# A change to a kernel

A Trainium2 kernel in Tile. Each change is traced through the code before it is run; then its result is given, and at the end why.

## The inputs

From the reference program:

~~~python
D_MODEL = 1024
BATCH = 1
SEQ = 512
DEPTH = 2
CHUNK = 64
QBLK = 128
POOL_WIDTH = D_MODEL
POOL_GROUPS = 4
POOL_GROUP = POOL_WIDTH // POOL_GROUPS
POOL_WINDOWS = (2, 4, 8, 16)
DIFF_QK_DIM = 128
DIFF_V_DIM = 2 * DIFF_QK_DIM
DIFF_HEADS = D_MODEL // DIFF_V_DIM
DIFF_QK_WIDTH = DIFF_HEADS * 2 * DIFF_QK_DIM
DIFF_V_WIDTH = DIFF_HEADS * DIFF_V_DIM
ROT_DIM = DIFF_QK_DIM // 4
ROPE_THETA = 500000.0
N_BRANCHES = 2
IN_WIDTH = POOL_WIDTH + 2 * DIFF_QK_WIDTH + DIFF_V_WIDTH + N_BRANCHES * D_MODEL
FFN_HIDDEN = -(-8 * D_MODEL // (3 * 256)) * 256
NORM_EPS = 1e-6
kernel_name = "hybrid_pool_diffattn_gated_block"
_drawn_inputs = setup_inputs
def setup_inputs(seed: int = 0) -> dict:
    key = jax.random.key(seed)
    ks = jax.random.split(key, 16)
    f32 = jnp.float32
    nrm = lambda k, shp, std: jax.random.normal(k, shp, f32) * std
    return {
        "x": jax.random.normal(ks[0], (BATCH, SEQ, D_MODEL), f32),
        "norm1_g": 1.0 + nrm(ks[1], (DEPTH, D_MODEL), 0.02),
        "w_in": nrm(ks[2], (DEPTH, D_MODEL, IN_WIDTH), D_MODEL ** -0.5),
        "q_norm_g": 1.0 + nrm(ks[3], (DEPTH, DIFF_QK_DIM), 0.02),
        "k_norm_g": 1.0 + nrm(ks[4], (DEPTH, DIFF_QK_DIM), 0.02),
        "lam_q1": nrm(ks[5], (DEPTH, DIFF_QK_DIM), 0.1),
        "lam_k1": nrm(ks[6], (DEPTH, DIFF_QK_DIM), 0.1),
        "lam_q2": nrm(ks[7], (DEPTH, DIFF_QK_DIM), 0.1),
        "lam_k2": nrm(ks[8], (DEPTH, DIFF_QK_DIM), 0.1),
        "subln_g": 1.0 + nrm(ks[9], (DEPTH, DIFF_V_DIM), 0.02),
        "pool_w": nrm(ks[10], (DEPTH, POOL_GROUPS, POOL_GROUP, POOL_GROUP), POOL_GROUP ** -0.5),
        "pool_scale": 1.0 + nrm(ks[11], (DEPTH, POOL_WIDTH), 0.02),
        "w_out": nrm(ks[12], (DEPTH, D_MODEL, D_MODEL), D_MODEL ** -0.5),
        "norm2_g": 1.0 + nrm(ks[13], (DEPTH, D_MODEL), 0.02),
        "w_ffn_in": nrm(ks[14], (DEPTH, D_MODEL, 2 * FFN_HIDDEN), D_MODEL ** -0.5),
        "w_ffn_out": nrm(ks[15], (DEPTH, FFN_HIDDEN, D_MODEL), FFN_HIDDEN ** -0.5),
    }
def setup_inputs(seed=0):
    import zlib
    import numpy as np
    out = dict(_drawn_inputs(seed))
    spreads = {}
    factors = {'q_norm_g': 6.743,
     'k_norm_g': 6.864,
     'lam_k2': 4.866,
     'subln_g': 5.255,
     'pool_scale': 4.975,
     'norm2_g': 3.154}
    for name, (base, spread) in spreads.items():
        noise = np.random.default_rng([zlib.crc32(name.encode()), seed]).standard_normal(out[name].shape)
        drawn = base * np.exp(spread * noise) if base else spread * noise
        out[name] = __import__('jax').numpy.asarray(drawn.astype(out[name].dtype))
    for name, factor in factors.items():
        out[name] = (out[name] * factor).astype(out[name].dtype)
    return out
~~~

## The kernel

This version passes the check below. Parts that the changes do not touch are left out, as marked.

~~~python
import heapq
import math
from contextlib import ExitStack
import concourse.bass as bass
import concourse.tile as tile
from concourse import mybir
from concourse.masks import make_identity
from concourse._compat import with_exitstack
F32 = mybir.dt.float32
F32R = mybir.dt.float32r
BF16 = mybir.dt.bfloat16
AF = mybir.ActivationFunctionType
ALU = mybir.AluOpType
AX = mybir.AxisListType
PSUM = bass.MemoryType.PSUM
P = 128
D = 1024
S = 512
L = 2
NT = S // P
KD = D // P
QK = 128
VD = 256
CHUNK = 64
ROT = 32
HALF = ROT // 2
THETA = 500000.0
FF = 2816
EPS = 1e-6
WINDOWS = (2, 4, 8, 16)
MASKED = -3.0e38
RAWS, SPLITS = 7, 6
WARM = 8
GROUPS = (0, 4, 8, 12, 16)
PRODUCTS = (1, 4, 5, 6, 2, 7, 3)
LOADS = {1: (0, 0), 4: (1, 4), 5: (1, 0), 2: (0, 4)}
UNITS = {(0, 2): [(-1, 0)], (0, 7): [(-1, 1)], (0, 3): [(-1, 2)], (1, 1): [(-1, 3)],
         (1, 7): [(0, 0)], (1, 3): [(0, 1)], (2, 1): [(0, 2)], (2, 4): [(0, 3)],
         (2, 7): [(1, 0)], (2, 3): [(1, 1)], (3, 1): [(1, 2)], (3, 4): [(1, 3)],
         (3, 7): [(2, 0)], (3, 3): [(2, 1)], (4, 1): [(2, 2)], (4, 7): [(2, 3)]}
ODD = 20
HIDDEN_AT = {ODD: ("m",), 0: ("mj", "u"), 4: ("pr", "m"), 8: ("mj", "u"), 12: ("pr", "m"), 16: ("mj", "u")}
R_QG, R_LAM = 0, 256
ORDER = (3, 2, 1, 0)
SCORE_WAIT, PROB_WAIT, AV_WAIT, NORM_WAIT, MERGE_WAIT = 33600, 25200, 11400, 15000, 15000
QK_AWAY, SCORE_AWAY, PROB_AWAY, AV_AWAY, MERGE_AWAY = 28000, 26000, 32000, 18000, 24000
NORMED, ROTATED, JOINED, GATED, SUMMED, GATE = 7200, 2400, 2400, 4800, 9600, 2400
HIDDEN_DELAYS = (26000, 28000), (8000, 14000)
def weight_plan():
    plan = []
    def block(name, layer, cols, k0=0, k1=KD):
        for k in range(k0, k1, 2):
            plan.append((name, layer, (k, k + 1), cols))
    def span(*parts):
        return [c for a, n in parts for c in range(a, a + n)]
    def qk(j):
        return span((1024 + 256 * j, 256), (2048 + 256 * j, 256))
    def vg(j):
        return span((3072 + 256 * j, 256), (5120 + 256 * j, 256))
    def ug(j):
        return span((256 * j, 256), (4096 + 256 * j, 256))
    def gate_up(f):
        return span((P * f, 256), (FF + P * f, 256))
    for layer in range(L):
        for i, j in enumerate(ORDER):
            block("w_in", layer, qk(j))
            if i >= 2:
                for cb in range(2):
                    k = 2 * ORDER[i - 2]
                    block("w_out", layer, span((512 * cb, 512)), k, k + 2)
            block("w_in", layer, vg(j))
            if i:
                block("w_in", layer, ug(ORDER[i - 1]))
        block("w_in", layer, ug(ORDER[3]))
        ks = [2 * j + a for j in ORDER[2:] for a in range(2)]
        for d in range(4):
            plan.append(("w_out", layer, ks, span((P * d, P), (P * (d + 4), P))))
        for k in range(4):
            plan.append(("w_ffn_in", layer, (k, k + 4), gate_up(ODD)))
        def out(f0, pairs):
            for i in pairs:
                plan.append(("w_ffn_out", layer, range(f0, f0 + 4), span((256 * i, 256))))
        def quarter(f0, side, k0, h):
            plan.append(("w_ffn_in", layer, (k0 + 2 * h, k0 + 2 * h + 1), gate_up(f0 + 2 * side)))
        for g, f0 in enumerate(GROUPS):
            for n in PRODUCTS:
                for h in range(2 if n in LOADS else 0):
                    quarter(f0, *LOADS[n], h)
                for source, i in UNITS.get((g, n), ()):
                    if source < 0:
                        if not i % 2:
                            block("w_ffn_out", layer, span((256 * i, 512)), ODD, ODD + 2)
                    else:
                        out(GROUPS[source], (i,))
        out(GROUPS[-2], range(4))
        out(GROUPS[-1], range(4))
    return plan
# ... lines 98 to 108 left out
):
    nc = tc.nc
    const = ctx.enter_context(tc.tile_pool(name="const", bufs=1))
    sb = ctx.enter_context(tc.tile_pool(name="sb", bufs=1))
    ps = ctx.enter_context(tc.tile_pool(name="ps", bufs=1, space=PSUM))
    hbm = ctx.enter_context(tc.tile_pool(name="hbm", bufs=1, space=bass.MemoryType.DRAM))
    def mm_ps():
        return ps.tile([P, 512], F32, name="mm", tag="mm", bufs=8)
    s_ps = tr_ps = mm_ps
    const.tile([P, 32], F32, name="pad")
    ident = const.tile([P, P], F32, name="ident")
    tab = const.tile([P, 2 * NT * ROT + 4 * 16], F32, name="tab")
    mhalf = const.tile([P, 4], F32, name="mhalf")
    scale = const.tile([P, 3 * L * KD + 4 * L], F32, name="scale")
    lam_tile = const.tile([P, 3 * L], F32, name="lam")
    neglam = [lam_tile[:, i:i + 1] for i in range(L)]
    l2s = [lam_tile[:, L + 2 * i:L + 2 * i + 2] for i in range(L)]
    cos_t = tab[:, :NT * ROT].rearrange("p (t r) -> p t r", t=NT)
    sin_t = tab[:, NT * ROT:2 * NT * ROT].rearrange("p (t r) -> p t r", t=NT)
    inv_t = tab[:, 2 * NT * ROT:].rearrange("p (j c) -> p j c", j=4)
    for tag, width, bufs in (("ss", 1, 4), ("r", 4, 4), ("ss4", 4, 4), ("st", 2, 4), ("mx", 2, 4), ("rc", 2, 4), ("sso", 1, 4),
                             ("head", 16, 2), ("stats", 24, 2)):
        sb.tile([P, width], F32, name=tag, tag=tag, bufs=bufs)
    sb.tile([P, 4, 4, ROT], F32, name="m12", tag="m12")
    halves = [sb.tile([P, 2, S], F32, name=f"res{i}", tag=f"res{i}") for i in range(KD // 2)]
    res = [halves[d // 2][:, d % 2, :] for d in range(KD)]
    lams = [sb.tile([P, 2, 2, QK], F32, name="lv", tag="up", bufs=2) for i in range(L)]
    sb.tile([P, 16 + S], F32, name="us", tag="us", bufs=2)
    def spread(row):
        return row.partition_broadcast(P)
    rotary, rms_rows = {}, {}
    def gain_column(layer, i):
        k = 3 * L * KD + 4 * layer + i
        return scale[:, k:k + 1]
    def head_gains(layer):
        g = sb.tile([P, 2, S], F32, name="hg", tag="hg")
        rms_rows[layer] = g[:, 1, :]
        cs, sn = rotary[layer] = [g[:, 0, i * VD:(i + 1) * VD].rearrange("p (a t r) -> p a t r", a=2, t=NT) for i in range(2)]
        row = sb.tile([P, 2, ROT], F32, name="gr", tag="m12")
        for a in range(2):
            nc.sync.dma_start(row[:, a, :], spread(rows[layer][R_QG + QK * a:R_QG + QK * a + ROT]))
        for a in range(2):
            def times(to, table, gains):
                nc.gpsimd.tensor_tensor(to, table, gains.unsqueeze(1).broadcast_to(list(table.shape)), op=ALU.mult)
# ... lines 153 to 158 left out
    def lambdas():
        for layer in range(L):
            lam_init = 0.8 - 0.6 * math.exp(-0.3 * layer)
            lv, nl = lams[layer], neglam[layer]
            lp = sb.tile([P, 2, QK], F32, name="lp", tag="qn", bufs=3)
            nc.vector.tensor_mul(lp, lv[:, :, 0, :], lv[:, :, 1, :])
            l2 = l2s[layer]
            nc.vector.tensor_reduce(l2, lp, axis=AX.X, op=ALU.add)
            nc.scalar.activation(l2, l2, AF.Exp)
            nc.vector.tensor_sub(nl, l2[:, 1:2], l2[:, 0:1])
            nc.vector.tensor_scalar_add(nl, nl, -lam_init)
    plan = weight_plan()
    at = [0]
    transfers = []
    def split(hi, lo, src):
        return nc.scalar.copy(hi, src), nc.vector.tensor_sub(lo, src, hi.bitcast(F32))
    def split_half(hi, lo, src):
        half = nc.scalar.activation(hi, src, AF.Copy, scale=0.5)
        return half, nc.vector.scalar_tensor_tensor(lo, src, 0.5, hi.bitcast(F32), op0=ALU.mult, op1=ALU.subtract)
    def loaded():
        i = at[0]
        at[0] += 1
        raw = sb.tile([P, 2, 512], F32, name="raw", tag="raw", bufs=RAWS)
        transfers.append(nc.sync.dma_start(raw.rearrange("p a b -> p (a b)"), wts[i]))
        return raw, i
    made = [None, None]
    def parts(raw, piece_no=None):
        hi = sb.tile([P, 2, 512], F32R, name="whi", tag="whi", bufs=SPLITS)
        lo = sb.tile([P, 2, 512], F32R, name="wlo", tag="wlo", bufs=SPLITS)
        if piece_no is None:
            made[:] = split(hi, lo, raw)
        else:
            nc.scalar.copy(hi, raw)
            made[0] = nc.scalar.activation(lo, raw, AF.Copy, scale=-1.0)
            nc.gpsimd.dma_start(lo.rearrange("p a b -> p (a b)"), wts[piece_no], accum_op=ALU.add)
        return hi, lo
    def rows_of(pair, n=2):
        hi, lo = (x.rearrange("p a b -> p (a b)").rearrange("p (k c) -> p k c", k=n) for x in pair)
        return [(hi[:, k, :], lo[:, k, :]) for k in range(n)]
    def piece(n=2, by_dma=False):
        raw, i = loaded()
        return rows_of(parts(raw, i if by_dma else None), n)
    def wblock(n):
        return [pair for _ in range(n // 2) for pair in piece()]
    clock = [0]
    waiting = []
    count = [0]
    running = [False]
    def later(delay, what):
        heapq.heappush(waiting, (clock[0] + delay, count[0], what))
        count[0] += 1
    def after(delay, what):
        if delay:
            later(delay, what)
        else:
            what()
    def run_due(done=None):
        if running[0]:
            return
        running[0] = True
        while waiting and (waiting[0][0] <= clock[0] if done is None else not done()):
            heapq.heappop(waiting)[2]()
        running[0] = False
        assert done is None or done()
    chain = [None]
    def chained():
        return tc.issue_after(chain[0].ins) if chain[0] is not None else ExitStack()
    def three(acc, a, b, start, stop):
        (ah, al), (bh, bl) = a, b
        check = dict(skip_group_check=True)
        nc.tensor.matmul(acc, lhsT=ah, rhs=bh, start=start, stop=False, **check)
        nc.tensor.matmul(acc, lhsT=ah, rhs=bl, start=False, stop=False, **check)
        last = nc.tensor.matmul(acc, lhsT=al, rhs=bh, start=False, stop=stop, **check)
        clock[0] += 3 * 512
        return last
    def in_turn(acc, pairs, start=True, stop=True):
        for i, (a, b) in enumerate(pairs):
            run_due()
            with chained() if not i else ExitStack():
                last = three(acc, a, b, start and not i, stop and i == len(pairs) - 1)
        chain[0] = last
    def product(acc, pairs):
        n = len(pairs)
        for i, ((ah, al), (bh, bl)) in enumerate(pairs):
            run_due()
            nc.tensor.matmul(acc, lhsT=ah, rhs=bh, start=i == 0, stop=False)
            nc.tensor.matmul(acc, lhsT=ah, rhs=bl, start=False, stop=False)
            last = nc.tensor.matmul(acc, lhsT=al, rhs=bh, start=False, stop=i == n - 1)
            clock[0] += 3 * acc.shape[-1]
        return last
    def transpose(dst, src):
        nc.tensor.transpose(dst, src, ident)
        clock[0] += 2 * P
    def turned(src, n, tag=None, bufs=1, near=None, wait=0):
        if near is None:
            near = sb.tile([P, n * P], F32, name="near", tag=tag, bufs=bufs)
        away = hbm.tile([P, n * P], F32, name="away", tag="away", bufs=8)
        nc.vector.transpose(near.rearrange("p (c k j) -> p k c j", c=4, k=n), src.rearrange("p (k c i) -> p k c i", k=n, c=4))
        nc.sync.dma_start(away, near)
        def back():
            for c in range(4):
                nc.sync.dma_start(
                    near[32 * c:32 * (c + 1), :].rearrange("i (q r) -> i q r", q=4),
                    away.rearrange("(q i) (c r) -> c i q r", q=4, c=4)[c])
        def back_behind():
            with tc.issue_after(transfers[-1].ins):
                back()
        if wait:
            later(wait, back_behind)
        else:
            back()
        return near.rearrange("p (q k j) -> p k q j", q=4, k=n)
    def squares_of(x):
        return x.rearrange("p k (q j) -> p k q j", q=4)
    def rsqrt_mean(ss, n, width, times=(1.0,), eps=None):
        r = sb.tile([P, width], F32, name="r", tag="r", bufs=4)
        part = width // len(times)
        for i, f in enumerate(times):
            cs = slice(i * part, (i + 1) * part)
            e = EPS / (f * f) if eps is None else eps[i]
            nc.vector.tensor_scalar(r[:, cs], ss[:, cs], 1.0 / (n * f * f), e, op0=ALU.mult, op1=ALU.add)
        nc.gpsimd.tensor_tensor(r, r, mhalf[:, :width], op=ALU.pow)
        return r
    def small(name, width=1):
        return sb.tile([P, width], F32, name=name, tag=name, bufs=4)
    ready = set()
    def need(*keys):
        run_due(lambda: all(k in ready for k in keys))
    def gain(i, k):
        return scale[:, L * KD + i * KD + k:L * KD + i * KD + k + 1]
    def new_xT():
        xh = sb.tile([P, KD, S], F32R, name="xh", tag="xh")
        xl = sb.tile([P, KD, S], F32R, name="xl", tag="xl")
        return xh, xl
    def pair(name, tag, n):
        return [sb.tile([P, n, S], F32R, name=name + part, tag=tag, bufs=2) for part in "hl"]
    def rotate(qn, t, layer):
        cs, sn = rotary[layer]
        both = sb.tile([P, 4, 4, ROT], F32, name="m12", tag="m12")
        def by(to, x, table):
            to, x = (v.rearrange("p (a h) r -> p a h r", a=2) for v in (to, x))
            nc.vector.tensor_mul(to, x, table.unsqueeze(2).broadcast_to(list(x.shape)))
        m1, m2 = both[:, 0], both[:, 1]
        by(m1, qn[:, :, :ROT], cs[:, :, t, :])
        for a in range(2):
            b = (1 - a) * HALF
            here = slice(a * HALF, (a + 1) * HALF)
            by(m2[:, :, here], qn[:, :, b:b + HALF], sn[:, :, t, here])
        nc.vector.tensor_add(qn[:, :, :ROT], m1, m2)
    def token(t):
        return slice(t * P, (t + 1) * P)
    nc.scalar.dma_start(scale, scales)
    cold = sb.tile([P, 512], BF16, name="cold", tag="mt", bufs=3)
    nc.vector.memset(cold, 0.0)
    loaded_table = sb.tile([P, 1], F32, name="table", tag="sso", bufs=4)
# ... lines 314 to 317 left out
    for _ in range(WARM):
        nc.tensor.matmul(warm, lhsT=cold[:, :P], rhs=cold, start=True, stop=True)
    xh, xl = new_xT()
    wraws = [sb.tile([P, 4, 512], F32, name="raw4", tag="qk", bufs=2) for _ in range(2)]
    first_acc = [tr_ps(), tr_ps(), s_ps(), s_ps()]
    squares = [None]
    ones = const.tile([P, 1], F32, name="ones")
    nc.vector.memset(ones, 1.0)
    stats = [None]
    folded = [None]
    def square_pair(src, n=2):
        sq = sb.tile([P, 2, S], F32, name="sq", tag="mj", bufs=2)
        if n == 1:
            nc.scalar.activation(sq, src[0], AF.Square)
        else:
            for a in range(2):
                nc.scalar.activation(sq[:, a, :], src[a], AF.Square)
        if squares[0] is None:
            squares[0] = sq
        else:
            nc.vector.tensor_add(squares[0], squares[0], sq)
    def token_stats(full, bank=mm_ps):
        st = sb.tile([P, 6, NT], F32, name="stats", tag="stats", bufs=2)
        stats[0] = st
        sq = sb.tile([P, S], F32, name="sq2", tag="ta", bufs=2)
        folded[0] = nc.vector.tensor_add(sq, squares[0][:, 0, :], squares[0][:, 1, :])
        squares[0] = None
        ss = bank()[:, :NT]
        for t in range(NT):
            nc.tensor.matmul(ss[:, t:t + 1], lhsT=sq[:, token(t)], rhs=ones, start=True, stop=True)
        nc.vector.tensor_scalar(st[:, 0, :], ss, 1.0 / D, EPS, op0=ALU.mult, op1=ALU.add)
        nc.gpsimd.tensor_tensor(st[:, 1, :], st[:, 0, :], mhalf, op=ALU.pow)
# ... lines 350 to 355 left out
    def first_step(i):
        xr = halves[i]
        wr = wraws[i // 2][:, i % 2 * 2:(i % 2 + 1) * 2, :]
        hi = sb.tile([P, 2, 512], F32R, name="whi", tag="whi", bufs=SPLITS)
        lo = sb.tile([P, 2, 512], F32R, name="wlo", tag="wlo", bufs=SPLITS)
        assert at[0] == i
        at[0] += 1
        for ks in (slice(0, 1), slice(1, 2)) if not i else (slice(0, 2),):
            for to, src in ((wr, wts), (xr, x_t)):
                nc.sync.dma_start(to[:, ks, :], src[i].rearrange("p (a s) -> p a s", a=2)[:, ks, :])
        for ks in ((slice(0, 1), slice(1, 2)) if not i else (slice(0, 2),)):
            with ExitStack() as behind:
                if ks.start:
                    behind.enter_context(tc.issue_after(made.ins))
                if i or ks.start:
                    split(hi[:, ks, :], lo[:, ks, :], wr[:, ks, :])
                else:
                    nc.scalar.copy(hi[:, 0, :], wr[:, 0, :])
# ... lines 374 to 386 left out
    def first_products(t, steps):
        for k, wh, wl in steps:
            ah, al = xh[:, k, token(t)], xl[:, k, token(t)]
            nc.tensor.matmul(first_acc[t], lhsT=ah, rhs=wh, start=not k, stop=False)
            nc.tensor.matmul(first_acc[t], lhsT=ah, rhs=wl, start=False, stop=False)
            nc.tensor.matmul(first_acc[t], lhsT=al, rhs=wh, start=False, stop=k == KD - 1)
            clock[0] += 3 * 512
    steps = [first_step(i) for i in range(KD // 2)]
    k, wh, wl = steps[0][0]
    for a, b in ((xh, wh), (xl, wh), (xh, wl)):
        for t in range(NT):
            nc.tensor.matmul(first_acc[t], lhsT=a[:, 0, token(t)], rhs=b, start=a is xh and b is wh, stop=False)
    clock[0] += 3 * NT * 512
    for step in steps[0][1:] + steps[1]:
        for t in range(NT):
            first_products(t, [step])
    nc.sync.dma_start(tab, tables)
    head_gains(0)
    def spread_rms(layer):
        row = tr_ps()
        for t in range(NT):
            transpose(row[:, token(t)], stats[0][:, 1, t:t + 1].broadcast_to([P, P]))
        nc.scalar.copy(rms_rows[layer], row)
    for layer in range(L):
        lam_init = 0.8 - 0.6 * math.exp(-0.3 * layer)
        if layer:
            head_gains(layer)
        later(81600, lambda layer=layer: spread_rms(layer))
        def x_tok(t):
            return [(xh[:, k, token(t)], xl[:, k, token(t)]) for k in range(KD)]
        def x_all(t0=0, t1=NT):
            return [(xh[:, k, t0 * P:t1 * P], xl[:, k, t0 * P:t1 * P]) for k in range(KD)]
        def cut(pairs, c0, c1):
            return [(h[:, c0:c1], l[:, c0:c1]) for h, l in pairs]
        def attention(j, before, then):
            if before is not None:
                need(*((layer, before, "s", t) for t in range(NT)))
            at_start = not layer and j == ORDER[0]
            roomy = layer and j == ORDER[0]
            norm_eps = {}
            qh, ql = pair("q", "qk", 4)
            mj = sb.tile([P, 2, S], F32, name="mj", tag="mj", bufs=2)
            def v_at(v, t):
                return v[:, t // 2, t % 2 * VD:(t % 2 + 1) * VD]
            def turn(t, qn):
                if at_start:
                    tp = tr_ps()
                    for h in range(4):
                        transpose(tp[:, h * P:(h + 1) * P], qn[:, h, :])
                    into, src = [x[:, :, token(t)] for x in (qh, ql)], tp.rearrange("p (h c) -> p h c", h=4)
                else:
                    into, src = [squares_of(x[:, :, token(t)]) for x in (qh, ql)], qn
                nc.scalar.activation(src[:, :2], src[:, :2], AF.Copy, scale=gain_column(layer, 0))
                split(*into, src)
                later(SCORE_WAIT if at_start else SCORE_AWAY, lambda: scores(t))
            def scores(t):
                width = (t + 1) * P
                pr = sb.tile([P, 2, S], F32, name="pr", tag="m" if at_start and t > 1 else "pr", bufs=2)
                prob = [pr[:, c, :width] for c in range(2)]
                st = small("st", 2)
                mx = small("mx", 2)
                for c in range(2):
                    sc = s_ps()
                    product(sc[:, :width], [(
                        (qh[:, c, token(t)], ql[:, c, token(t)]), (qh[:, 2 + c, :width], ql[:, 2 + c, :width]))])
                    nc.vector.memset(sc[:CHUNK, width - CHUNK:width], MASKED)
                    nc.vector.tensor_reduce(mx[:, c:c + 1], sc[:, :width], axis=AX.X, op=ALU.max, negate=True)
                    nc.scalar.activation(prob[c], sc[:, :width], AF.Exp, bias=mx[:, c:c + 1], accum_out=st[:, c:c + 1])
                norm_eps[j, t] = rc = small("rc", 2)
                def joined():
                    nc.vector.reciprocal(rc[:, 1:2], st[:, 1:2])
                    nc.vector.scalar_tensor_tensor(rc[:, 0:1], rc[:, 1:2], st[:, 0:1], neglam[layer], op0=ALU.mult, op1=ALU.mult)
                    nc.vector.scalar_tensor_tensor(prob[0], prob[1], rc[:, 0:1], prob[0], op0=ALU.mult, op1=ALU.add)
                    nc.scalar.activation(rc[:, 1:2], st[:, 0:1], AF.Square, scale=EPS ** 0.5 / (1.0 - lam_init))
                    if at_start:
                        later(PROB_WAIT + (4000 if t == NT - 1 else 0) - JOINED, lambda: turn_prob(t, prob[0]))
                    else:
                        near = turned(prob[0], t + 1, *(("ta", 2) if roomy else ()), near=None if roomy else prob[1])
                        later(PROB_AWAY - JOINED, lambda: turn_prob(t, near))
                    ready.add((layer, j, "s", t))
                after(JOINED, joined)
            def turn_prob(t, pr):
                if at_start:
                    tp = tr_ps()
                    for k in range(t + 1):
                        transpose(tp[:, token(k)], pr[:, token(k)])
                if at_start and t % 2:
                    ah, al = (sb.tile([P, S], F32R, name="a" + p, tag="u", bufs=2) for p in "hl")
                elif roomy and t % 2:
                    both = sb.tile([P, 2, S], F32R, name="a", tag="m", bufs=2)
                    ah, al = both[:, 0, :], both[:, 1, :]
                else:
                    ah, al = (sb.tile([P, S], F32R, name="a" + p, tag="a" + p) for p in "hl")
                width = (t + 1) * P
                if at_start:
                    split(ah[:, :width], al[:, :width], tp[:, :width])
                else:
                    split(*(squares_of(x[:, :width].rearrange("p (k c) -> p k c", c=P)) for x in (ah, al)), pr)
                later(AV_WAIT if at_start else AV_AWAY, lambda: weighted(t, ah, al))
            def weighted(t, ah, al):
                if (layer, j, "v", t) not in ready:
                    later(2400, lambda: weighted(t, ah, al))
                    return
                o = mm_ps()[:, :VD]
                product(o, [((ah[:, token(k)], al[:, token(k)]), (v_at(vh, k), v_at(vl, k))) for k in range(t + 1)])
                ss = small("sso")
                m = sb.tile([P, VD], F32, name="mt", tag="mt", bufs=3)
                nc.scalar.activation(m, o, AF.Square, accum_out=ss)
                r = rsqrt_mean(ss, VD, 1, (1.0 - lam_init,), [norm_eps[j, t][:, 1:2]])
                def gated():
                    nc.vector.scalar_tensor_tensor(m, o, r, tb[t // 2][:, t % 2, :], op0=ALU.mult, op1=ALU.mult)
                    ready.add((layer, j, "o", t))
                    if at_start:
                        later(MERGE_WAIT - GATED, lambda: turn_out(t, m))
                    else:
                        near = turned(m, 2, "mt", 3)
                        later(MERGE_AWAY - GATED, lambda: turn_out(t, near))
                after(GATED, gated)
            def turn_out(t, m):
                if at_start:
                    tp = tr_ps()
                    for a in range(2):
                        transpose(tp[:, a * P:(a + 1) * P], m[:, a * P:(a + 1) * P])
                    into, src = mj[:, :, token(t)], tp[:, :VD].rearrange("p (a c) -> p a c", a=2)
                else:
                    into, src = squares_of(mj[:, :, token(t)]), m
                for a in range(2):
                    nc.scalar.activation(into[:, a], src[:, a], AF.Copy, scale=gain_column(layer, 2 + a))
                ready.add((layer, j, "mj", t))
            if not at_start:
                w = wblock(KD)
            held = []
            def evicted(t, acc):
                qn = sb.tile([P, 4, QK], F32, name="qn", tag="qn", bufs=3)
                ss = small("ss4", 4)
                for h in range(4):
                    nc.scalar.activation(qn[:, h, :], acc[:, h * QK:(h + 1) * QK], AF.Square, accum_out=ss[:, h:h + 1])
                r = rsqrt_mean(ss, QK, 4, (QK ** -0.5, 1.0), [stats[0][:, i, t:t + 1] for i in (3, 4)])
                def normed():
                    for h in range(4):
                        nc.scalar.activation(qn[:, h, :], acc[:, h * QK:(h + 1) * QK], AF.Copy, scale=r[:, h:h + 1])
                    after(ROTATED, rotated)
                def rotated():
                    rotate(qn, t, layer)
                    tag = ("us", 2) if roomy and t % 2 else ("qn", 3)
                    near = qn if at_start else turned(qn.rearrange("p h c -> p (h c)"), 4, *tag)
                    later((17400 + 5700 * t if at_start else QK_AWAY) - NORMED - ROTATED, lambda: turn(t, near))
                after(NORMED, normed)
            for t in range(NT):
                if at_start:
                    acc = first_acc[t]
                    first_products(t, steps[2])
                    if t == 1:
                        token_stats(True)
                        evicted(*held.pop())
                    first_products(t, steps[3])
                    if not t:
                        held.append((t, acc))
                        continue
                else:
                    acc = mm_ps()
                    product(acc, list(zip(x_tok(t), w)))
                    if layer and j == ORDER[0] and t < 2:
                        held.append((t, acc))
                        if not t:
                            continue
                        token_stats(True, s_ps)
                        evicted(*held.pop(0))
                evicted(t, acc)
                if t == 1 and then is not None:
                    then()
            if before is not None:
                need(*((layer, before, "o", t) for t in range(NT)))
            vh, vl = pair("v", "v", 2)
            tb = [sb.tile([P, 2, VD], F32, name="tb", tag="tb", bufs=2) for _ in range(2)]
            with tc.issue_after(folded[0].ins) if at_start else ExitStack():
                w = wblock(KD)
            if at_start:
                with tc.issue_after(transfers[-1].ins):
                    for i in range(L):
                        nc.sync.dma_start(lams[i].rearrange("p a b c -> p (a b c)"), spread(rows[i][R_LAM:R_LAM + 4 * QK]))
            for t in range(NT):
                acc = mm_ps()
                product(acc, list(zip(x_tok(t), w)))
# ... lines 571 to 576 left out
                ready.add((layer, j, "v", t))
                if at_start and t == 1:
                    lambdas()
            return mj
        def pool_weights(j):
            raw = sb.tile([P, 2, VD], F32, name="pwr", tag="raw", bufs=RAWS)
            nc.scalar.dma_start(raw.rearrange("p a b -> p (a b)"), pool_w[layer, j])
            both = sb.tile([P, 2, 2, VD], F32R, name="pw", tag="pw")
            hi, lo = both[:, 0], both[:, 1]
            split(hi, lo, raw)
            return [(hi[:, a, :], lo[:, a, :]) for a in range(2)]
        def windowed(j, c, acc, uh, ul):
            window = WINDOWS[j]
            up = sb.tile([P, 16 + S], F32, name="up", tag="up", bufs=2)
# ... lines 591 to 593 left out
            while step < window:
                cur = sb.tile([P, 16 + S], F32, name="us", tag="us", bufs=2)
# ... lines 596 to 598 left out
            head = sb.tile([P, 16], F32, name="head", tag="head", bufs=2)
# ... lines 600 to 603 left out
            def rounded():
                split(uh[:, c, :], ul[:, c, :], prev[:, 16:])
                ready.add((layer, j, "u", c))
            after(SUMMED, rounded)
        def merged(j, mj, mh, ml):
# ... lines 609 to 616 left out
            for c in range(2):
                acc = mm_ps()
                product(acc, list(zip(cut(w, VD + c * P, VD + (c + 1) * P), x_all())))
                ta = sb.tile([P, S], F32, name="ta", tag="ta", bufs=2)
                nc.vector.tensor_mul(ta, acc, rms_rows[layer])
                gates.append(ta)
                def bent(c=c, ta=ta):
                    nc.scalar.activation(ta, ta, AF.Tanh, scale=0.5)
                    ready.add((layer, j, "g", c))
                after(GATE, bent)
            need(*((layer, j, "mj", t) for t in range(NT)), *((layer, j, x, c) for x in "ug" for c in range(2)))
            for c in range(2):
                y = mm_ps()
                product(y, list(zip(cut(pw, c * P, (c + 1) * P), [(uh[:, a, :], ul[:, a, :]) for a in range(2)])))
                ta = gates[c]
                k = KD * layer + 2 * j + c
                nc.vector.scalar_tensor_tensor(ta, ta, 1.0, y, op0=ALU.add, op1=ALU.mult)
                nc.vector.scalar_tensor_tensor(ta, ta, scale[:, k:k + 1], mj[:, c, :], op0=ALU.mult, op1=ALU.add)
                split_half(mh[:, c, :], ml[:, c, :], ta)
        def add_out(d, acc, cs=slice(0, S)):
            return nc.vector.tensor_add(res[d][:, cs], acc, res[d][:, cs])
        def cols(pairs, i):
            return cut(pairs, i * P, (i + 1) * P)
        class Sets:
            def __init__(self):
                self.xh, self.xl = new_xT()
                self.raw = []
                self.made = {}
            def put(self, i):
                g = [gain(2 * layer + 1, d) for d in (i, i + 4)]
                raw = sb.tile([P, 2, S], F32, name="xg", tag=("u", "pr")[i // 2], bufs=2)
                self.raw.append(raw)
                for a in range(2):
                    nc.scalar.activation(raw[:, a, :], res[i + 4 * a], AF.Copy, scale=g[a])
                hi, lo = ([x[:, i, :], x[:, i + 4, :]] for x in (self.xh, self.xl))
                for a in range(2):
                    split(hi[a], lo[a], raw[:, a, :])
                square_pair([res[i], res[i + 4]])
            def sums(self):
                t1 = [sb.tile([P, 4, VD], F32R, name="xt" + p, tag="v", bufs=2) for p in "hl"]
                two = [sb.tile([P, 2, 4, VD], F32R, name="xr" + p, tag="qk", bufs=2) for p in "hl"]
                left, right = slice(0, VD), slice(VD, S)
                for i, raw in enumerate(self.raw):
                    a, b = raw[:, 0, :], raw[:, 1, :]
                    nc.vector.tensor_sub(a[:, left], a[:, right], a[:, left])
                    split(t1[0][:, i, :], t1[1][:, i, :], a[:, left])
                for i, raw in enumerate(self.raw):
                    a, b = raw[:, 0, :], raw[:, 1, :]
                    nc.vector.tensor_sub(a[:, right], b[:, right], a[:, right])
                    nc.vector.tensor_sub(b[:, right], b[:, right], a[:, left])
                    split(two[0][:, 0, i, :], two[1][:, 0, i, :], b[:, right])
                    nc.vector.tensor_sub(b[:, left], b[:, left], b[:, right])
                self.made = {5: t1, 6: [x[:, 0] for x in two], 7: [x[:, 1] for x in two]}
            def third(self):
                for i, raw in enumerate(self.raw):
                    split(*(x[:, i, :] for x in self.made[7]), raw[:, 0, VD:])
            def fourth(self):
                for i, raw in enumerate(self.raw):
                    split(self.xh[:, i, VD:], self.xl[:, i, VD:], raw[:, 1, :VD])
            def of(self, n):
                if n in self.made:
                    return self.made[n]
                ks, cs = {1: (0, 0), 2: (4, 0), 3: (4, VD), 4: (0, VD)}[n]
                return [x[:, ks:ks + 4, cs:cs + VD] for x in (self.xh, self.xl)]
        def project_out(j):
            w = []
            for d in range(KD):
                if not d % 4:
                    w = piece()
                acc = mm_ps()
                product(acc, [(cols(w, d % 4)[a], (ms[j][0][:, a, :], ms[j][1][:, a, :])) for a in range(2)])
                add_out(d, acc)
        def last_out(x):
            for i in range(4):
# ... lines 691 to 694 left out
                if not i:
                    for a in range(2):
                        in_turn(accs[a], pairs[a][:2], stop=False)
                for a in range(2):
                    in_turn(accs[a], pairs[a][0 if i else 2:], i > 0)
# ... lines 700 to 702 left out
        class Hidden:
            def __init__(self, f0, tag):
                self.f0 = f0
                self.parts = [sb.tile([P, 2, 2, VD], F32R, name="f" + p, tag=tag, bufs=2) for p in "hl"]
                self.h = {}
                for i in range(2):
                    hidden[f0 + i] = [x[:, :, i, :] for x in self.parts]
            def put(self, half, t, gate, up):
                if half not in self.h:
                    self.h[half] = sb.tile([P, 2, 2, P], F32, name="h", tag="tb", bufs=2)
                h = self.h[half]
                n = 2 * half + t
                th = sb.tile([P, VD], F32, name="th", tag="mt", bufs=3)
# ... lines 716 to 719 left out
                if t:
                    back, done = HIDDEN_DELAYS[self.f0 >= GROUPS[-1] and self.f0 < ODD]
                    near = turned(h.rearrange("p i t c -> p (i t c)"), 4, ("up", "us")[half], 2, wait=back)
                    later(back + done, lambda: self.back(half, near))
            def back(self, half, near):
                with tc.issue_after(made[0].ins), tc.issue_after(made[1].ins):
                    split(*(squares_of(x[:, half].rearrange("p i c -> p (i c)").rearrange("p (k c) -> p k c", c=P))
                            for x in self.parts), near)
                ready.add((layer, self.f0, half))
        def odd_group(x):
            to = Hidden(ODD, *HIDDEN_AT[ODD])
            w = [piece(2, k % 2 > 0) for k in range(4)]
            accs = [mm_ps(), mm_ps(), tr_ps(), tr_ps()]
            for k in range(4):
                for t in range(NT):
                    in_turn(accs[t], [((x.xh[:, k + 4 * a, token(t)], x.xl[:, k + 4 * a, token(t)]), w[k][a])
                                      for a in range(2)], not k)
                if not k:
                    x.sums()
            x.fourth()
            token_stats(False)
            for t in range(NT):
                to.put(t // 2, t % 2, accs[t][:, :VD], accs[t][:, VD:])
        def out_unit(d, w, f0, n, end=False):
            need(*((layer, f, half) for f in range(f0, f0 + n, 2) for half in range(2)))
            spans = [slice(0, S)] if not end or d < KD - 1 else [slice(0, VD), slice(VD, S)]
            for cs in spans:
                acc = mm_ps()
                if len(spans) == 1:
                    into = acc.rearrange("p (a b) -> p a b", a=2)
                    moving = [hidden[f] for f in range(f0, f0 + n)]
                else:
                    acc = acc[:, :VD]
                    into = acc
                    moving = [[x[:, cs.start // VD, :] for x in hidden[f]] for f in range(f0, f0 + n)]
                in_turn(into, list(zip(w, moving)))
                add_out(d, acc, cs)
                if end:
                    nc.sync.dma_start(out[d][:, cs], res[d][:, cs])
        odd_piece = [None]
        def odd_units(i):
            if not i % 2:
                odd_piece[0] = piece()
            for a in range(2):
                out_unit(2 * i + a, cols(odd_piece[0], 2 * (i % 2) + a), ODD, 2)
        def pair_units(f0, i, end=False):
            w = piece(4)
            for a in range(2):
                out_unit(2 * i + a, cols(w, a), f0, 4, end)
        def group(g, x):
            f0 = GROUPS[g]
            to = [Hidden(f0 + 2 * i, HIDDEN_AT[f0][i]) for i in range(2)]
            sets, raws = {}, {}
            a, b, c = [s_ps() for _ in range(2)], None, [tr_ps() for _ in range(2)]
            def temp(tag, bufs=1):
                return sb.tile([P, 512], F32, name="c" + tag, tag=tag, bufs=bufs)
            def prepare(n):
# ... lines 777 to 783 left out
                for h in range(2):
# ... lines 785 to 788 left out
                    elif n == 6:
                        made_of = sb.tile([P, 2, 512], F32, name="s2", tag=("pw", "hg")[h])
# ... lines 791 to 798 left out
                    sets[n].append(parts(made_of))
            def multiply(n, to, start=True):
                xs = x.of(n)
                for h in range(2):
                    w = rows_of(sets[n][h])
                    for t in range(2):
                        in_turn(to[t], [(tuple(p[:, 2 * h + k, token(t)] for p in xs), w[k]) for k in range(2)],
                                start and not h)
            x1, x2, x4 = [None] * 2, [None] * 2, [None] * 2
            for n in PRODUCTS:
                prepare(n)
# ... lines 810 to 813 left out
                for t in range(2):
                    if n == 1:
                        x1[t] = temp("ta", 2)
                        nc.scalar.copy(x1[t], a[t])
                    elif n == 4:
                        x4[t] = temp(*(("qn", 3), ("m12",))[t])
                        nc.scalar.copy(x4[t], b[t])
                    elif n == 6:
                        x2[t] = temp("qn", 3)
                        nc.vector.tensor_add(x2[t], b[t], x1[t])
                    elif n == 2:
                        to[0].put(0, t, a[t][:, :VD], a[t][:, VD:])
                    elif n == 7:
                        nc.vector.tensor_add(x1[t], b[t], x1[t])
                        c22 = temp(("ah", "al")[t])
                        nc.vector.tensor_add(c22, c[t], x1[t])
                        to[1].put(1, t, c22[:, :VD], c22[:, VD:])
# ... lines 831 to 833 left out
                if n == 7:
                    for t in range(2):
                        nc.vector.tensor_add(x4[t], x4[t], x1[t])
                        to[1].put(0, t, x4[t][:, :VD], x4[t][:, VD:])
                if n == 5 and not g:
                    x.third()
                for source, i in UNITS.get((g, n), ()):
# ... lines 841 to 844 left out
        def next_x(i):
            nonlocal xh, xl
            if not i:
                xh, xl = new_xT()
            for d in (2 * i, 2 * i + 1):
                g = gain(2 * layer + 2, d)
                nc.scalar.activation(xh[:, d, :], res[d], AF.Copy, scale=g)
                nc.vector.scalar_tensor_tensor(xl[:, d, :], res[d], g, xh[:, d, :].bitcast(F32), op0=ALU.mult, op1=ALU.subtract)
            square_pair([res[2 * i], res[2 * i + 1]])
        ms, mjs = {}, {}
        def mix(i):
            j = ORDER[i]
            if i == 2:
                need(*((layer, ORDER[3], "s", t) for t in range(NT)))
                ms[j] = pair("m", "qk", 4)
            else:
                ms[j] = pair("m", "m", 2)
            merged(j, mjs[j], *ms[j])
# ... lines 863 to 876 left out
        for i in range(4):
            pair_units(GROUPS[-1], i, layer == L - 1)
            if layer < L - 1:
                next_x(i)
    assert at[0] == len(plan) and not waiting
def constants():
    import numpy as np
# ... lines 884 to 888 left out
    def by_token(a):
        return a.reshape(NT, P, ROT).transpose(1, 0, 2).reshape(P, NT * ROT)
# ... lines 891 to 895 left out
def kernel(**inputs):
# ... lines 897 to 920 left out
    args = [nc.dram_tensor(k, v.shape, mybir.dt.from_np(v.dtype), kind="ExternalInput").ap() for k, v in arrays.items()]
    args.append(nc.dram_tensor("out_0", (KD, P, S), F32, kind="ExternalOutput").ap())
# ... lines 923 to 927 left out
~~~

## The check

Each version is built for the chip and then run in the instruction-level simulator with its race detector on. The run must end, and the outputs must be finite and agree with the reference within bounds. A version can fail by a data race, a semaphore race, a deadlock, NaN or inf, wrong values, a read of memory that it has not written, or a refusal by the build. The simulator fills memory that was never written with NaN and refuses most reads of bytes that still belong to an earlier tile. Tile gives a tile its slot at its first write; tiles of one tag take their slots in the order in which the code first writes them, while other ready work may be reordered; a deadlock over slots is found when the kernel is built. The race detector takes semaphore waits and drains, with what follows from them, as order. Queue order serves between TensorE's matmuls and transposes, except in the row-tile case below; on another engine it does not order a compute instruction's write after an earlier compute instruction's read, whatever the distance. It also counts as data races, when nothing orders them, two engines on one PSUM bank and 32-partition quadrant, reads included; two matmuls from different row tiles of one tiling mode into one bank and quadrant; and two Pool instructions in which different Q7 cores both read or both write the same 16 partitions, the cores being counted from each operand's start partition. A wait on an engine's compute instruction covers its earlier compute instructions. Most reads of SBUF or PSUM bytes last written under another tensor's name are refused, padding included.

## Change 1, to the kernel above

~~~diff
--- before.py
+++ after.py
@@ -42,9 +42,10 @@
 HIDDEN_AT = {ODD: ("m",), 0: ("mj", "u"), 4: ("pr", "m"), 8: ("mj", "u"), 12: ("pr", "m"), 16: ("mj", "u")}
 R_QG, R_LAM = 0, 256
 ORDER = (3, 2, 1, 0)
-SCORE_WAIT, PROB_WAIT, AV_WAIT, NORM_WAIT, MERGE_WAIT = 33600, 25200, 11400, 15000, 15000
+SCORE_WAIT, PROB_WAIT, AV_WAIT = 33600, 25200, 11400
 QK_AWAY, SCORE_AWAY, PROB_AWAY, AV_AWAY, MERGE_AWAY = 28000, 26000, 32000, 18000, 24000
 NORMED, ROTATED, JOINED, GATED, SUMMED, GATE = 7200, 2400, 2400, 4800, 9600, 2400
+EARLY_BACK = 9600
 HIDDEN_DELAYS = (26000, 28000), (8000, 14000)
 def weight_plan():
     plan = []
@@ -249,7 +250,7 @@
     def transpose(dst, src):
         nc.tensor.transpose(dst, src, ident)
         clock[0] += 2 * P
-    def turned(src, n, tag=None, bufs=1, near=None, wait=0):
+    def turned(src, n, tag=None, bufs=1, near=None, wait=0, behind=True):
         if near is None:
             near = sb.tile([P, n * P], F32, name="near", tag=tag, bufs=bufs)
         away = hbm.tile([P, n * P], F32, name="away", tag="away", bufs=8)
@@ -264,7 +265,7 @@
             with tc.issue_after(transfers[-1].ins):
                 back()
         if wait:
-            later(wait, back_behind)
+            later(wait, back_behind if behind else back)
         else:
             back()
         return near.rearrange("p (q k j) -> p k q j", q=4, k=n)
@@ -429,7 +430,7 @@
             def v_at(v, t):
                 return v[:, t // 2, t % 2 * VD:(t % 2 + 1) * VD]
             def turn(t, qn):
-                if at_start:
+                if at_start and t < 2:
                     tp = tr_ps()
                     for h in range(4):
                         transpose(tp[:, h * P:(h + 1) * P], qn[:, h, :])
@@ -458,18 +459,13 @@
                     nc.vector.scalar_tensor_tensor(rc[:, 0:1], rc[:, 1:2], st[:, 0:1], neglam[layer], op0=ALU.mult, op1=ALU.mult)
                     nc.vector.scalar_tensor_tensor(prob[0], prob[1], rc[:, 0:1], prob[0], op0=ALU.mult, op1=ALU.add)
                     nc.scalar.activation(rc[:, 1:2], st[:, 0:1], AF.Square, scale=EPS ** 0.5 / (1.0 - lam_init))
-                    if at_start:
-                        later(PROB_WAIT + (4000 if t == NT - 1 else 0) - JOINED, lambda: turn_prob(t, prob[0]))
-                    else:
-                        near = turned(prob[0], t + 1, *(("ta", 2) if roomy else ()), near=None if roomy else prob[1])
-                        later(PROB_AWAY - JOINED, lambda: turn_prob(t, near))
+                    near = turned(prob[0], t + 1, *(("ta", 2) if roomy else ()), near=None if roomy else prob[1],
+                                  wait=EARLY_BACK * at_start, behind=False)
+                    wait = PROB_WAIT + (4000 if t == NT - 1 else 0) if at_start else PROB_AWAY
+                    later(wait - JOINED, lambda: turn_prob(t, near))
                     ready.add((layer, j, "s", t))
                 after(JOINED, joined)
             def turn_prob(t, pr):
-                if at_start:
-                    tp = tr_ps()
-                    for k in range(t + 1):
-                        transpose(tp[:, token(k)], pr[:, token(k)])
                 if at_start and t % 2:
                     ah, al = (sb.tile([P, S], F32R, name="a" + p, tag="u", bufs=2) for p in "hl")
                 elif roomy and t % 2:
@@ -478,10 +474,7 @@
                 else:
                     ah, al = (sb.tile([P, S], F32R, name="a" + p, tag="a" + p) for p in "hl")
                 width = (t + 1) * P
-                if at_start:
-                    split(ah[:, :width], al[:, :width], tp[:, :width])
-                else:
-                    split(*(squares_of(x[:, :width].rearrange("p (k c) -> p k c", c=P)) for x in (ah, al)), pr)
+                split(*(squares_of(x[:, :width].rearrange("p (k c) -> p k c", c=P)) for x in (ah, al)), pr)
                 later(AV_WAIT if at_start else AV_AWAY, lambda: weighted(t, ah, al))
             def weighted(t, ah, al):
                 if (layer, j, "v", t) not in ready:
@@ -496,20 +489,11 @@
                 def gated():
                     nc.vector.scalar_tensor_tensor(m, o, r, tb[t // 2][:, t % 2, :], op0=ALU.mult, op1=ALU.mult)
                     ready.add((layer, j, "o", t))
-                    if at_start:
-                        later(MERGE_WAIT - GATED, lambda: turn_out(t, m))
-                    else:
-                        near = turned(m, 2, "mt", 3)
-                        later(MERGE_AWAY - GATED, lambda: turn_out(t, near))
+                    near = turned(m, 2, "mt", 3, wait=EARLY_BACK * at_start, behind=False)
+                    later(MERGE_AWAY - GATED, lambda: turn_out(t, near))
                 after(GATED, gated)
             def turn_out(t, m):
-                if at_start:
-                    tp = tr_ps()
-                    for a in range(2):
-                        transpose(tp[:, a * P:(a + 1) * P], m[:, a * P:(a + 1) * P])
-                    into, src = mj[:, :, token(t)], tp[:, :VD].rearrange("p (a c) -> p a c", a=2)
-                else:
-                    into, src = squares_of(mj[:, :, token(t)]), m
+                into, src = squares_of(mj[:, :, token(t)]), m
                 for a in range(2):
                     nc.scalar.activation(into[:, a], src[:, a], AF.Copy, scale=gain_column(layer, 2 + a))
                 ready.add((layer, j, "mj", t))
@@ -529,7 +513,8 @@
                 def rotated():
                     rotate(qn, t, layer)
                     tag = ("us", 2) if roomy and t % 2 else ("qn", 3)
-                    near = qn if at_start else turned(qn.rearrange("p h c -> p (h c)"), 4, *tag)
+                    plain = at_start and t < 2
+                    near = qn if plain else turned(qn.rearrange("p h c -> p (h c)"), 4, *tag, wait=EARLY_BACK * at_start, behind=False)
                     later((17400 + 5700 * t if at_start else QK_AWAY) - NORMED - ROTATED, lambda: turn(t, near))
                 after(NORMED, normed)
             for t in range(NT):
~~~

### Trace

1. The hunks, in order.
- Constants: NORM_WAIT and MERGE_WAIT go, EARLY_BACK = 9600 comes. The printed users of MERGE_WAIT are removed below.
- `turned`: new argument `behind`, which selects `back` or `back_behind` when `wait` is set.
- `turn`: PE transposes only for `at_start and t < 2`; t = 2, 3 take the `squares_of` path.
- `joined`: the probabilities always go through `turned`, in the first head with near = prob[1] (tags "pr"/"m") and an "away" tile in DRAM.
- `turn_prob`: PE transposes into an "mm" bank removed; one `split` from SBUF remains.
- `gated`: always `turned(m, 2, "mt", 3, ...)`, so a second "mt" tile per token in the first head.
- `turn_out`: PE transposes removed.
- `rotated`: for `at_start` and t ≥ 2, a new "near" tile in tag "qn" (3 slots).

2. Values of the new arguments. `at_start = not layer and j == ORDER[0]` is a bool, so `EARLY_BACK * at_start` is 9600 or 0. With 0, `turned` calls `back()` at once, as before, so other heads are unchanged. In the first head `roomy` is 0, so near = prob[1] and the qn tag is ("qn", 3).

3. Shapes and operands. For qn, n = 4: near is [128, 512], returned as [P, 4, 4, 32]; `squares_of(x[:, :, token(t)])` is [P, 4, 4, 32]. For t = 2 probabilities, n = 3, width 384: near is viewed "p (q k j)" with j = 32, and the target [P, 3, 4, 32]. For m, n = 2. The near tiles are F32 in SBUF on DVE, ACT and DMA; no PSUM operand meets a DMA. `back` writes all of near in four 32-partition stripes from `away`, which was fully written. These close.

4. Is a result consumed before its `back` is traced? In `rotated`, back lies at +9600 and `turn` at +19200 or later for t = 2. In `joined` it is +9600 against +22800. In `gated` it is +9600 against 24000 − 4800 = 19200. The heap pops by time, also when `need` drains it, so each back precedes its reader. DMA completion between the away write, its read-back and the split is covered by Tile's semaphores.

5. Tag "qn", three slots. Put time 0 at `evicted(0)`. `first_products` never calls `run_due`, so the evictions fall at 0, 3072, 9216 and 15360, and qn0..qn3 are all traced before any `normed`. The v products begin at 15360, in steps of 1536:
- 15360: normed0, normed1; 16896: normed2; 18432: rotated0, rotated1, setting turn0 at 26232 and turn1 at 31932.
- 19968: rotated2, writing near2; 26112: rotated3, writing near3.

First-write order is qn0, qn1, qn2, qn3, near2, near3, later lp. Can it stick? qn3 takes qn0's slot after turn0's PE transposes. near2 takes qn1's after turn1's. Writing near2 lets qn2 go, so near3 has a slot; that frees qn3 for lp. turn0 and turn1 read neither near tile. No cycle.

6. Clock up to the scores. turn0 runs at 27648 (+1024 for four transposes), setting scores0 at 62272. turn1 runs at 33280 (+1024), setting scores1 at 34304 + 33600 = 67904. turn2 runs at 40448 with no transposes, setting scores2 at 74048. turn3 runs at 51200, setting scores3 at 84800. scores0 runs at 63488 (+768) and sets joined0 at 66656. The 32 v products end at 67328.

7. The next head's attention opens with `need(*((layer, before, "s", t) ...))`. The calls are left out; the plan puts the second head's qk block directly after the first head's vg block, so before = ORDER[0] is taken. The drain runs entries early, while the clock moves only by the matmuls:
- joined0 at 67328: turn_prob0 at 67328 + 22800 = 90128.
- scores1 (+1536) to 68864; joined1: turn_prob1 at 91664.
- spread_rms, due at −9216 + 81600 = 72384, adds 1024: 69888.
- scores2 (+2304) to 72192; joined2: turn_prob2 at 94992.
- scores3 (+3072) to 75264; joined3: turn_prob3 at 75264 + 26800 = 102064.

The drain squeezes the tokens close together.

8. The second head's qk products run from 75264 in steps of 1536. turn_prob no longer adds to the clock.
- 90624: turn_prob0, weighted0 due at 102024.
- 92160: turn_prob1, weighted1 due at 103560.
- 95232: turn_prob2, weighted2 due at 106632.
- 102912: weighted0 runs, +768 gives 103680, and `after(GATED, gated)` sets gated0 at 108480. In the same loop turn_prob3, then weighted1: clock 105216, gated1 at 110016.
- 106752: weighted2, due at 106632, runs before gated0.

9. Tag "mt", three slots. `weighted` does `m = sb.tile([P, VD], F32, name="mt", tag="mt", bufs=3)` and writes it at once: `nc.scalar.activation(m, o, AF.Square, accum_out=ss)`. So m0, m1 and m2 are first written, in that order, before gated0 is traced. gated0 then calls `turned(m, 2, "mt", 3, ...)`, whose near0 is a fourth tile of the tag, first written by `nc.vector.transpose` reading m0. Can a slot be free for near0? The old `cold` tile is long done. m0 is released only after that very transpose. m1 is released only after near1's transpose and m2 only after near2's, and both are first written after near0. All three slots are held by tiles waiting on near0 or its successors: a cycle.

10. Does reordering escape it? Other ready work may move, but first writes within a tag keep code order: m0, m1, m2, near0. Nothing can free a slot in between. Before the change `turn_out` read m directly into PSUM, so m0 freed its slot without needing another "mt" tile. In later heads scores and probabilities are mostly spread by whole qk blocks of 12288 per token, far beyond GATED = 4800, so m and near mostly alternate there. The tightness belongs to the drained first head.

11. Sensitivity of that order. weighted2 trails weighted0 by 4608 in due time. gated0 trails weighted0's due time by at least 768 + 4800 = 5568, and here by 6456. Omitted lines would have to shift the clock by over a thousand to turn it. The visible lines of `token_stats` and the v loop add nothing beyond what is counted.

12. Remaining places. An "away" tile is last read by its `back`, which needs no later away tile. `pr` in tag "m" for t = 2, 3 is last read in turn_prob, before `ms` is written after its `need` on "mj". The removed "mm" banks only relax PSUM. No new Pool instruction appears.

13. Weighing. Layouts, read-back order and the qn tag hold. The "mt" tag does not: three m tiles fill its slots before the first near tile that would release them. That follows from the traced order on every schedule, and such a slot deadlock appears when the kernel is built, before any value is computed. The forecast is a deadlock over tag "mt" in the first head; the assumption carried is the unseen call's `before`.

Verdict before the run: it deadlocks (chance of passing: 8 in 100).

### Result

The version deadlocked.

~~~text
DeadlockException: Deadlock detected!
Tile us_1402 (needed by I-1403, InstMemset from kernel.py::581) is waiting for a slot of tag 'us' (without tag= or offset=, a tile's tag is its name) of pool 'sb' (bufs=2); all of that tag's slots are held by us_1396, us_1399.
Tile up_2328 (needed by I-2329, InstMemset from kernel.py::576) is waiting for a slot of tag 'up' (without tag= or offset=, a tile's tag is its name) of pool 'sb' (bufs=2); all of that tag's slots are held by up_1393, up_1465.
Tile near_876 (needed by I-878, InstStreamTranspose from kernel.py::257) is waiting for a slot of tag 'mt' of pool 'sb' (bufs=3); all of that tag's slots are held by mt_830, mt_847, mt_866.
Tile whi_1308 (needed by I-1310, InstTensorCopy from kernel.py::175) is waiting for a slot of tag 'whi' (without tag= or offset=, a tile's tag is its name) of pool 'sb' (bufs=6); all of that tag's slots are held by whi_1032, whi_1038, whi_1044, whi_1050, whi_1296, whi_1302.
Tile raw_1807 (needed by I-1808, InstDMACopy from kernel.py::183) is waiting for a slot of tag 'raw' (without tag= or offset=, a tile's tag is its name) of pool 'sb' (bufs=7); all of that tag's slots are held by raw_1306, raw_1312, raw_1628, raw_1634, raw_1640, raw_1646, raw_1752.
If the tiles on a line above must be live at the same time, raise bufs= for their tag or give some of them another tag.
  line 908, in kernel: with tile.TileContext(nc) as tc:
~~~

## Trying a fix

Step 9 found it: near_876, written by the InstStreamTranspose of `turned`, waits for a fourth slot of tag 'mt', while mt_830, mt_847 and mt_866, the first head's first three `m` tiles, hold its three slots. The copy needs a tag whose slots do not depend on it.

~~~diff
--- before.py
+++ after.py
@@ -490,5 +490,5 @@
                     nc.vector.scalar_tensor_tensor(m, o, r, tb[t // 2][:, t % 2, :], op0=ALU.mult, op1=ALU.mult)
                     ready.add((layer, j, "o", t))
-                    near = turned(m, 2, "mt", 3, wait=EARLY_BACK * at_start, behind=False)
+                    near = turned(m, 2, *(("ta", 2) if at_start else ("mt", 3)), wait=EARLY_BACK * at_start, behind=False)
                     later(MERGE_AWAY - GATED, lambda: turn_out(t, near))
                 after(GATED, gated)
~~~

Each transpose into `ta` now frees its `m`. The third and fourth copies wait only for the first two `turn_out` reads. The `need` on "o" places all four copies before the second head's `vh`, ahead of the likely `merged` call that takes `ta` for gates. At 1 KiB a copy fits the existing 2 KiB slots, so no space is added. Remaining risks are a left-out user of `ta` or a fault the build refusal hid; success is still more likely. Chance of passing: 82 in 100.

The patched version passed the check.

The run confirms that the whole kernel builds and agrees with the reference; the patched version was not run on a chip. The patch cures the fault for the check and keeps every DRAM-transposed path of the change. It gives up some freedom: in the first head the third and fourth copies wait for earlier `turn_out` reads. The forecast's `merged` call is a guess at left-out lines. The printed lines show no other place to mend.

## Why change 1 failed

The deciding rule, from the check's text, is that tiles of one tag are first written in code order, so the first copy, traced after the first three `m` tiles, can never take a slot ahead of them. They fill the tag, and the first of them is freed only by the transpose that writes that copy. Before the change the first head's `turn_out` transposed `m` on TensorE into an "mm" bank, so `m` needed no second "mt" tile. Later heads did call `turned` on "mt", but there most tokens come further apart, and a third `m` does not come before the first copy.

On a chip. The build stops while the instructions are being ordered, so no program exists and nothing reaches a chip.

The trace in hindsight. Step 9 decided it, with step 10's rule on first writes; both hold.

Recounted, step 11's 768 + 4800 = 5568 and 108480 − 102024 = 6456 hold, as does 106632 − 102024 = 4608.

Step 7 rested on the unseen call for `before`, and step 8's times on the left-out lines of the v loop and on the second head's unseen `then`, which could move the clock after its second token; the result bears out the order, not each time. Step 5's finding on "qn" is borne out by the patched version, which passed with near2 and near3 still in that tag.

To carry over. When a callback starts allocating a second tile from the tag of the tile it reads, count how many first tiles the schedule writes before the first callback runs, and compare with that tag's `bufs`.
